# A change to a kernel

A Trainium2 kernel in Tile for eight cores. Each change is traced through the code before it is run; then its result is given, and at the end why.

## The inputs

From the reference program:

~~~python
D_MODEL = 1024
BATCH = 1
SEQ = 512
DEPTH = 1
CHUNK = 64
HEAD_DIM = 64
A_HEADS = 4
IDX_HEADS = 4
IDX_DIM = 64
TOPK_MAX = 256
A_QBLOCK = 64
B_HEADS = 4
B_PREV_CHUNKS = 8
B_REL_PAST = 256
B_REL_FUTURE = CHUNK - 1
B_REL_SIZE = B_REL_PAST + B_REL_FUTURE + 1
C_HEADS = 4
C_KV_HEADS = 2
WINDOW = 128
C_PREV_CHUNKS = WINDOW // CHUNK - 1
D_HEADS = 4
SB_QBLOCK = 128
T5_BUCKETS = 32
T5_MAX_DIST = 128
T5_HEADS = A_HEADS + C_HEADS
N_BRANCH = 4
BRANCH_WIDTH = 4 * HEAD_DIM
D_FF = -(-(8 * D_MODEL) // (3 * 256)) * 256
ALPHA = (2 * DEPTH) ** 0.25
BETA = (8 * DEPTH) ** -0.25
LN_EPS = 1e-5
NEG_INF = -1e30
IN_WIDTH = sum(IN_SIZES)
kernel_name = 'hybrid_chunk_streaming_block'
_drawn_inputs = setup_float32
def setup_float32(seed: int = 0) -> dict:
    key = jax.random.key(0)
    ks = jax.random.split(key, 14)
    def nrm(k, shape, scale):
        return jax.random.normal(k, shape, jnp.float32) * scale
    return {
        'x': nrm(ks[0], (BATCH, SEQ, D_MODEL), 1.0),
        'w_in': nrm(ks[1], (DEPTH, D_MODEL, IN_WIDTH), D_MODEL ** -0.5),
        'rel_bias_b': nrm(ks[2], (DEPTH, B_REL_SIZE, B_HEADS), 0.5),
        'sinks_c': nrm(ks[3], (DEPTH, C_HEADS), 1.0),
        'w_branch': nrm(ks[4], (DEPTH, N_BRANCH, BRANCH_WIDTH, D_MODEL), BETA * BRANCH_WIDTH ** -0.5),
        'w_out': nrm(ks[5], (DEPTH, D_MODEL, D_MODEL), BETA * D_MODEL ** -0.5),
        'ln_mix_g': 1.0 + nrm(ks[6], (DEPTH, D_MODEL), 0.02),
        'ln_mix_b': nrm(ks[7], (DEPTH, D_MODEL), 0.02),
        'w_ffn_in': nrm(ks[8], (DEPTH, D_MODEL, 2 * D_FF), D_MODEL ** -0.5),
        'w_ffn_out': nrm(ks[9], (DEPTH, D_FF, D_MODEL), BETA * D_FF ** -0.5),
        'ln_ffn_g': 1.0 + nrm(ks[10], (DEPTH, D_MODEL), 0.02),
        'ln_ffn_b': nrm(ks[11], (DEPTH, D_MODEL), 0.02),
        't5_table': nrm(ks[12], (T5_BUCKETS, T5_HEADS), 0.5),
    }
def setup_float32(seed=0):
    import zlib
    import numpy as np
    out = dict(_drawn_inputs(seed))
    spreads = {}
    factors = {'rel_bias_b': 5.977,
     'sinks_c': 22.656,
     'ln_mix_b': 2.751,
     'ln_ffn_g': 8.556,
     'ln_ffn_b': 8.278,
     't5_table': 3.354}
    for name, (base, spread) in spreads.items():
        noise = np.random.default_rng([zlib.crc32(name.encode()), seed]).standard_normal(out[name].shape)
        drawn = base * np.exp(spread * noise) if base else spread * noise
        out[name] = jnp.asarray(drawn.astype(out[name].dtype))
    for name, factor in factors.items():
        out[name] = (out[name] * factor).astype(out[name].dtype)
    return out
def setup_inputs():
    return {k: jnp.asarray(v).astype(jnp.bfloat16) for k, v in setup_float32(0).items()}
~~~

## The kernel

This version passes the check below.

~~~python
import math
import numpy as np
import ml_dtypes
from concourse import mybir
import concourse.bass as bass
from concourse.masks import make_identity
from concourse.kernels.custom_comms.mesh import (
    tile_mesh_allgather_device,
    tile_mesh_alltoall_device,
)
BF = mybir.dt.bfloat16
F = mybir.dt.float32
AF = mybir.ActivationFunctionType
OP = mybir.AluOpType
AX = mybir.AxisListType
ET = mybir.EngineType
G = [list(range(8))]
ALPHA = 2 ** 0.25
EPS = 1e-5
NEG = -1e30
ALLC = ("core_a", "core_b", "hbm")
def input_shard_spec():
    return {
        "x": (None, ALLC, None),
        "w_ffn_out": (None, ALLC, None),
    }
def _bucket(rel):
    n = np.abs(rel)
    large = 8 + (np.log(np.maximum(n, 1).astype(np.float32) / np.float32(8))
                 / np.float32(math.log(16.0)) * np.float32(8)).astype(np.int32)
    large = np.minimum(large, 15)
    return np.where(rel > 0, 16, 0) + np.where(n < 8, n, large)
def _tables():
    u = np.arange(1024)
    sel5 = np.zeros((32, 1024), np.float32)
    sel5[_bucket(np.clip(u - 511, -511, 511)), u] = 1
    k = np.arange(512)
    adm = np.zeros((8, 512), np.float32)
    cm = np.zeros((8, 128), np.float32)
    md = np.zeros((8, 128, 4, 64), np.float32)
    p = np.arange(128)
    for c in range(8):
        adm[c] = np.where(k < 64 * (c + 1), 0.0, NEG)
        for kt in range(4):
            md[c, :, kt, :] = np.where((kt * 128 + p)[:, None] < 64 * c + np.arange(64)[None, :], 0.0, NEG)
    cm[0, :64] = NEG
    sq = np.zeros((8, 128, 4, 64), np.float32)
    for c in range(8):
        for t in range(64):
            sq[c, 64 * (c % 2) + t, c // 2, t] = 0.125
    cst = np.zeros((5, 128, 128), np.float32)
    q = p % 64
    same = (q[:, None] == q[None, :])
    lo, hi = p < 64, p >= 64
    cst[0] = -1.0 * (p[:, None] >= p[None, :])
    cst[1] = same * lo[:, None] * NEG
    cst[2] = same * hi[:, None] * NEG
    cst[3] = same
    cst[4] = same & ~(lo[:, None] & hi[None, :])
    b = lambda a: np.ascontiguousarray(a.astype(ml_dtypes.bfloat16))
    return dict(sel5=b(sel5), adm=b(adm), cm=b(cm), md=b(md.reshape(8, 128, 256)), sq=b(sq.reshape(8, 128, 256)), cst=b(cst.transpose(1, 0, 2)))
def kernel(tc, ins, outs):
    nc = tc.nc
    x, w_in, wbr, wout = ins["x"], ins["w_in"], ins["w_branch"], ins["w_out"]
    wfi, wfo = ins["w_ffn_in"], ins["w_ffn_out"]
    out = outs[0]
    T = {n: nc.inline_tensor(a, name="tb_" + n) for n, a in _tables().items()}
    spid = nc.sync.partition_id()
    gpid = nc.gpsimd.partition_id()
    dma = nc.sync.dma_start
    mm, act, V_, P_, S_ = nc.tensor.matmul, nc.scalar.activation, nc.vector, nc.gpsimd, nc.scalar
    with tc.sbuf_pool(name="sb", bufs=1) as sb, tc.psum_pool(name="ps", bufs=8) as pp, \
            tc.tile_pool(name="dr", bufs=1, space=bass.MemoryType.DRAM) as dr, \
            tc.manual_schedule(engines={ET.PE, ET.Activation, ET.DVE, ET.Pool, ET.SP}):
        share = dict(og0="al0", og1="al1", x1_0="xT0", x1_1="xT1", zp="wg", sg0="rel", t2="th0", t1="th1")
        def st(shape, dt, name):
            return sb.tile(shape, dt, name=name, tag=share.get(name, name))
        def pt(shape, name, dt=F):
            return pp.tile(shape, dt, name=name, tag="ps")
        def wcols(t, c0, n):
            return t[0, :, bass.ds(c0, n)].rearrange("(k p) c -> p k c", p=128)
        def dep(a, b):
            tc.add_manual_dep(a.ins if hasattr(a, "ins") else a, (b.ins if hasattr(b, "ins") else b).name,
                              mybir.DependencyInfo(mybir.DependencyClass.Sync, mybir.DependencyReason.DATA), reason="dma order")
        class Exchange:
            def __init__(self, stream, shared):
                self.cm = tc.collective(replica_groups=G, shared_outs=shared, sems=len(shared), stream=stream)
                self.cc, self.i, self.n = self.cm.__enter__(), 0, len(shared)
            def send(self, o, i, rearrange=None):
                sem = self.cc.sems[self.i]
                pat = dict(rearrange=rearrange) if rearrange else dict(repeat="R p f -> S p R f")
                inc = self.cc.remote_dma_broadcast_einops(o, i, remote_sem=sem, **pat)
                self.cc.wait_inc(sem, inc, acquire=[o])
                self.i += 1
                if self.i == self.n:
                    self.cm.__exit__(None, None, None)
        wz = st([128, 512], BF, "wz")
        V_.memset(wz[:], 0.0)
        xc = st([128, 512], BF, "xc")
        for h in range(2):
            dma(out=xc[64 * h:64 * h + 64, :], in_=x[0, :, 512 * h:512 * h + 512])
        adma = nc.scalar.dma_start
        apid = nc.scalar.partition_id()
        wik = st([128, 8, 68], BF, "wik")
        dma(out=wik[:], in_=w_in[0, :, 1024:1092].rearrange("(k p) c -> p k c", p=128))
        wiq = st([128, 8, 256], BF, "wiq")
        dma(out=wiq[:], in_=w_in[0, :, 768:1024].rearrange("(k p) c -> p k c", p=128))
        lnr = st([128, 4, 512], BF, "lnr")
        V_.memset(lnr[:], 0.0)
        sel2 = st([128, 128], BF, "sel2")
        V_.memset(sel2[:], 0.0)
        V_.memset(sel2[0:1, 0:64], 1.0)
        V_.memset(sel2[32:33, 64:128], 1.0)
        adm2 = st([128, 256], BF, "adm2")
        for j in range(2):
            adma(out=adm2[64 * j:64 * j + 64, :],
                in_=T["adm"][bass.ds(apid, 1), 256 * j:256 * j + 256].broadcast_to([64, 256]))
        nc.scalar.preload_act_table_set("exp_and_others")
        sel5 = st([32, 1024], BF, "sel5")
        adma(out=sel5[:], in_=T["sel5"][:, :])
        t5 = st([32, 8], BF, "t5")
        adma(out=t5[:], in_=ins["t5_table"][:, :])
        rb = st([64, 5, 4], BF, "rb")
        adma(out=rb[:], in_=ins["rel_bias_b"][0, :, :].rearrange("(k p) c -> p k c", p=64))
        off4 = spid * 128 + 256 + 836 * ((spid + 6) // 8) + 512 * (spid // 4) + 256 * ((spid + 2) // 8)
        w4 = st([128, 8, 256], BF, "w4")
        def load_w4(hf):
            for g in range(2):
                i_ = dma(out=w4[:, 4 * hf:4 * hf + 4, 128 * g:128 * g + 128],
                         in_=w_in[0, 512 * hf:512 * hf + 512, bass.ds(off4 + 256 * g, 128)].rearrange("(k p) c -> p k c", p=128))
                if hf == 0 and g == 0:
                    dep(i_, i_ikc)
        xT = [st([128, 8, 4, 64], BF, f"xT{h}") for h in range(2)]
        xTf = [t[:].rearrange("p r k t -> p r (k t)") for t in xT]
        ikT = st([128, 8, 64], BF, "ikT")
        ident = st([128, 128], BF, "ident")
        make_identity(nc, ident[:])
        ex1 = Exchange("e1", [xTf[0], ikT[:], xTf[1]])
        iqz = st([128, 4, 64], BF, "iqz")
        P_.memset(iqz[:], 0.0)
        flip = st([128, 128], BF, "flip")
        P_.memset(flip[:], 0.0)
        P_.affine_select(out=flip[0:64, 0:64], in_=flip[0:64, 0:64], compare_op=OP.not_equal, fill=1.0, base=-63,
                         pattern=[[1, 64]], channel_multiplier=1)
        def warm(n, nm):
            p = pt([128, 512], "pwarm" + nm)
            for i in range(n):
                mm(p[:], lhsT=wz[:, 0:128], rhs=wz[:], start=True, stop=True)
        warm(4, "0")
        xcT = st([128, 8, 64], BF, "xcT")
        p = pt([128, 4, 2, 64], "pxT", BF)
        for k in range(4):
            nc.tensor.transpose(p[:, k, :, :].rearrange("p h t -> p (h t)"), xc[:, 128 * k:128 * k + 128], ident[:])
        V_.tensor_copy(xcT[:].rearrange("p (h k) t -> p k h t", h=2), p[:])
        V_.tensor_copy(flip[64:128, 64:128], flip[0:64, 0:64])
        ex1.send(xTf[0], xcT[:, 0:4, :].rearrange("p k t -> p (k t)"))
        pik = pt([128, 64], "pik")
        for k in range(8):
            for j in range(2):
                mm(pik[64 * j:64 * j + 64, :], lhsT=wik[:, k, 0:64], rhs=xcT[:, k, :], start=(k == 0), stop=(k == 7))
        ikc = st([128, 64], BF, "ikc")
        i_ikc = V_.tensor_copy(ikc[:], pik[:])
        ex1.send(ikT[:], ikc[:])
        ex1.send(xTf[1], xcT[:, 4:8, :].rearrange("p k t -> p (k t)"))
        al = [st([128, 8, 512], BF, f"al{m}") for m in range(2)]
        qr = st([96, 8, 64], BF, "qr")
        gT = st([128, 4, 8, 64], BF, "gT")
        gTx = gT[:].rearrange("p i (h m) t -> p (i h) m t", h=2)
        ex2 = Exchange("e2", [al[0][:], al[1][:], qr[:], gTx])
        admz = st([128, 512], BF, "admz")
        cmz = st([128, 128], BF, "cmz")
        ones = st([128, 128], BF, "ones")
        nones = st([128, 128], BF, "nones")
        ones1k = st([128, 128], BF, "ones1k")
        epst = st([128, 2], F, "epst")
        qz = {b: st([128, 2, 128], BF, "qz" + b) for b in "ABCD"}
        P_.memset(admz[:], 0.0)
        P_.memset(cmz[:], 0.0)
        P_.memset(nones[:], -1.0)
        P_.memset(ones[:], 1.0)
        P_.memset(ones1k[:], 1.0 / 1024)
        P_.memset(epst[:, 0:1], 0.0)
        P_.memset(epst[:, 1:2], EPS)
        for b in "DBCA":
            P_.memset(qz[b][:], 0.0)
        d1 = st([128, 128], BF, "d1")
        d2 = st([128, 128], BF, "d2")
        a_hi = float(np.float32(ml_dtypes.bfloat16(ALPHA)))
        a_lo = float(np.float32(ml_dtypes.bfloat16(ALPHA - a_hi)))
        P_.tensor_scalar(out=d1[:], in0=ident[:], scalar1=a_hi, scalar2=None, op0=OP.mult)
        P_.tensor_scalar(out=d2[:], in0=ident[:], scalar1=a_lo, scalar2=None, op0=OP.mult)
        warm(3, "00")
        piq = pt([128, 2, 64], "piq")
        for m in range(2):
            for k in range(8):
                mm(piq[:, m, :], lhsT=wiq[:, k, 128 * m:128 * m + 128], rhs=xcT[:, k, :], start=(k == 0), stop=(k == 7))
        for h2 in range(2):
            V_.tensor_copy(iqz[64 * h2:64 * h2 + 64, h2::2, :], piq[64 * h2:64 * h2 + 64, :, :])
        piw = pt([128, 4], "piw")
        for j in range(2):
            for k in range(8):
                mm(piw[64 * j:64 * j + 64, :], lhsT=xcT[:, k, :], rhs=wik[:, k, 64:68], start=(k == 0), stop=(k == 7))
        iw = st([128, 4], F, "iw")
        V_.tensor_copy(iw[:], piw[:])
        rel = st([128, 4, 256], F, "rel")
        S = st([128, 256], F, "S")
        for h in range(4):
            ps = pt([128, 256], f"psc{h}")
            for j in range(2):
                mm(ps[64 * j:64 * j + 64, :], lhsT=iqz[:, h, :], rhs=ikT[:, 4 * j:4 * j + 4, :], start=True, stop=True)
            act(out=rel[:, h, :], in_=ps[:], func=AF.Relu)
        for h in range(4):
            V_.scalar_tensor_tensor(out=S[:], in0=rel[:, h, :], scalar=iw[:, h:h + 1],
                                    in1=(adm2[:] if h == 0 else S[:]), op0=OP.mult, op1=OP.add)
        L = st([128, 128], F, "L")
        W = st([128, 256], F, "W")
        def topk(lo, hi):
            for it in range(lo, hi):
                V_.max(out=L[:, 8 * it:8 * it + 8], in_=(S if it == 0 else W)[:])
                if it < 15:
                    V_.match_replace(out=W[:], in_to_replace=L[:, 8 * it:8 * it + 8],
                                     in_values=(S if it == 0 else W)[:], imm_value=-3e38)
        ext5 = st([8, 1024], BF, "ext5")
        extb = st([4, 1024], BF, "extb")
        pe5 = [pt([8, 512], f"pe5{h}") for h in range(2)]
        for h in range(2):
            mm(pe5[h][:], lhsT=t5[:], rhs=sel5[:, 512 * h:512 * h + 512], start=True, stop=True)
        peb = pt([4, 320], "peb")
        for k in range(5):
            mm(peb[:, 256 - 64 * k:320 - 64 * k], lhsT=rb[:, k, :], rhs=flip[0:64, 0:64], start=True, stop=True)
        S_.copy(extb[:, 255:575], peb[:])
        S_.copy(ext5[:, 0:512], pe5[0][:])
        S_.copy(ext5[:, 512:1024], pe5[1][:])
        P_.tensor_copy(extb[:, 0:255], extb[:, 255:256].broadcast_to([4, 255]))
        P_.tensor_copy(extb[:, 575:1024], extb[:, 574:575].broadcast_to([4, 449]))
        wq = st([128, 8, 96], BF, "wq")
        load_w4(0)
        load_w4(1)
        for i, c0 in enumerate((0, 1092, 1860)):
            dma(out=wq[:, :, 32 * i:32 * i + 32], in_=wcols(w_in, spid * 32 + c0, 32))
        mneg = st([128, 4, 64], BF, "mneg")
        selq = st([128, 4, 64], BF, "selq")
        dma(out=selq[:], in_=T["sq"][bass.ds(spid, 1), :, :].rearrange("o p (k q) -> p (o k) q", k=4))
        dma(out=mneg[:], in_=T["md"][bass.ds(spid, 1), :, :].rearrange("o p (k q) -> p (o k) q", k=4))
        wg = st([128, 8, 512], BF, "wg")
        def load_wg(hf):
            return dma(out=wg[:, :, 256 * hf:256 * hf + 256], in_=wcols(w_in, spid * 512 + (3140 + 256 * hf), 256))
        load_wg(0)
        wb = st([128, 4, 2, 1024], BF, "wb")
        def load_wb(i):
            return dma(out=wb[:, i, :, :], in_=wbr[0, i, :, :].rearrange("(k p) c -> p k c", p=128))
        d5 = dr.tile([8, 1024], BF, name="d5")
        db = dr.tile([4, 1024], BF, name="db")
        dma(out=d5[:], in_=ext5[:])
        dma(out=db[:], in_=extb[:])
        dma(out=admz[0:1, :], in_=T["adm"][bass.ds(spid, 1), :])
        biA = st([128, 2, 512], BF, "biA")
        biB = st([128, 2, 512], BF, "biB")
        biC = st([128, 2, 128], BF, "biC")
        def load_bias(t, d, r0, u0, n):
            for h2 in range(2):
                a = d[r0 + h2:r0 + h2 + 1, u0:u0 + 8] if u0 is not None else d[r0 + h2:r0 + h2 + 1, bass.ds(448 - spid * 64, 8)]
                dma(out=t[64 * h2:64 * h2 + 64, :, :], in_=bass.AP(a.tensor, a.offset, [[1, 64], [2048, 2], [1, n]]))
        load_bias(biB, db, 0, None, 512)
        load_bias(biC, d5, 4, 384, 128)
        load_bias(biA, d5, 0, None, 512)
        dma(out=cmz[0:1, :], in_=T["cm"][bass.ds(spid, 1), :])
        snk = st([128, 2], BF, "snk")
        for h2 in range(2):
            dma(out=snk[64 * h2:64 * h2 + 64, :], in_=ins["sinks_c"][0:1, h2::2].broadcast_to([64, 2]))
        cst = st([128, 5, 128], BF, "cst")
        dma(out=cst[:], in_=T["cst"][:, :, :])
        ntri, ndup, m1, m2 = cst[:, 0, :], [cst[:, 1, :], cst[:, 2, :]], cst[:, 3, :], cst[:, 4, :]
        topk(0, 15)
        lnb = st([128, 4, 512], BF, "lnb")
        def ln_row(i):
            p = pt([128, 512], f"plnr{i}")
            mm(p[:], lhsT=sel2[:], rhs=lnr[:, i, :], start=True, stop=True)
            S_.copy(lnb[:, i, :], p[:])
        warm(2, "1")
        blk = [st([128, 512], BF, f"blk{m}") for m in range(2)]
        pb = [pt([128, 512], f"p4_{m}") for m in range(2)]
        for h in range(2):
            for k4 in range(4):
                k = 4 * h + k4
                mm(pb[0][:], lhsT=w4[:, k, 0:128], rhs=xT[h][:, :, k4, :], start=(k == 0), stop=(k == 7))
            for kt in range(4):
                for k4 in range(4):
                    k = 4 * h + k4
                    for j in range(2):
                        mm(pb[1][64 * j:64 * j + 64, 128 * kt:128 * kt + 128], lhsT=xT[h][:, 2 * kt + j, k4, :],
                           rhs=w4[:, k, 128:256], start=(k == 0 and kt == 0), stop=(k == 7 and kt == 3))
        S_.copy(blk[0][:], pb[0][:])
        ex2.send(al[0][:], blk[0][:])
        i_b1 = S_.copy(blk[1][:], pb[1][:])
        ex2.send(al[1][:], blk[1][:])
        pq = pt([96, 512], "pqq")
        for k in range(8):
            mm(pq[:], lhsT=wq[:, k, :], rhs=xT[k // 4][:, :, k % 4, :], start=(k == 0), stop=(k == 7))
        qs = st([96, 512], BF, "qs")
        S_.mul(qs[:], pq[:], 0.125)
        ex2.send(qr[:], qs[:].rearrange("p (s t) -> p s t", s=8), "R p S t -> S p R t")
        load_wg(1)
        i_ = load_wb(3)
        dep(i_, i_b1)
        for i in (1, 2, 0):
            load_wb(i)
        alf = [t[:].rearrange("p r t -> p (r t)") for t in al]
        def qz_D():
            p = pt([128, 2, 64], "pqD")
            for pr in range(2):
                for kt in range(4):
                    mm(p[:, pr, :], lhsT=al[1][:, 4 + pr, 128 * kt:128 * kt + 128], rhs=selq[:, kt, :],
                       start=(pr == 0 and kt == 0), stop=(pr == 1 and kt == 3))
            for h2 in range(2):
                S_.copy(qz["D"][64 * h2:64 * h2 + 64, :, 64 * h2:64 * h2 + 64], p[64 * h2:64 * h2 + 64, :, :])
        def qz_(b):
            bi = "ABC".index(b)
            for h2 in range(2):
                for hf in range(2):
                    r0 = 64 * h2 + 32 * hf
                    P_.tensor_copy(qz[b][r0:r0 + 32, :, 64 * h2:64 * h2 + 64], qr[32 * bi:32 * bi + 32, 2 * h2 + hf::4, :])
        kC = st([128, 2, 128], BF, "kC")
        vCT = st([128, 128], BF, "vCT")
        for kv in range(2):
            for h2 in range(2):
                P_.tensor_copy(kC[64 * h2:64 * h2 + 64, kv, :], alf[0][64 * kv:64 * kv + 64, bass.ds(gpid * 64 + (4 * 512 - 64), 128)])
        P_.tensor_copy(vCT[:], alf[0][:, bass.ds(gpid * 64 + (5 * 512 - 64), 128)])
        qz_("B")
        qz_("C")
        qz_("A")
        half = st([128, 128], F, "half")
        P_.tensor_scalar(out=half[:], in0=m1, scalar1=0.5, scalar2=None, op0=OP.mult)
        gt4 = st([128, 4, 512], BF, "gt4")
        th = [st([128, 512], F, f"th{i}") for i in range(2)]
        pg = {}
        def gate_mm(m, k0=0, k1=8):
            if k0 == 0:
                pg[m] = pt([128, 512], f"pg{m}")
            for k in range(k0, k1):
                mm(pg[m][:], lhsT=wg[:, k, 128 * m:128 * m + 128], rhs=xT[k // 4][:, :, k % 4, :], start=(k == 0), stop=(k == 7))
        def gate_act(m):
            act(out=th[m % 2][:], in_=pg[m][:], func=AF.Tanh, scale=0.5)
            if m < 2:
                return act(out=gt4[:, m, :], in_=th[m % 2][:], func=AF.Copy, scale=0.5, bias=0.5)
        def gate_fin(m, eng):
            return eng.tensor_scalar(out=gt4[:, m, :], in0=th[m % 2][:], scalar1=0.5, scalar2=0.5, op0=OP.mult, op1=OP.add)
        VC = st([128, 128], BF, "VC")
        oT = st([128, 4, 2, 64], BF, "oT")
        sp = [st([128, 4, 128], BF, f"sp{pr}") for pr in range(2)]
        aT = [st([128, 4, 128], BF, f"aT{pr}") for pr in range(2)]
        pD, plB, plA, pZ = {}, {}, {}, {}
        def d_z0(pr, nm, stop):
            p = pt([128, 4, 128], f"{nm}{pr}")
            mm(p[:].rearrange("p k (h q) -> p k h q", h=2), lhsT=ident[:],
               rhs=mneg[:].unsqueeze(2).broadcast_to([128, 4, 2, 64]), start=True, stop=False)
            for kt in range(4):
                mm(p[:, kt, :], lhsT=al[0][:, 6 + pr, 128 * kt:128 * kt + 128], rhs=qz["D"][:, pr, :], start=False,
                   stop=(stop and kt == 3))
            return p
        def b_logits(pr):
            plB[pr] = p = pt([128, 512], f"plB{pr}")
            mm(p[:], lhsT=flip[:], rhs=biB[:, pr, :], start=True, stop=False)
            mm(p[:], lhsT=ones[:], rhs=admz[:], start=False, stop=False)
            mm(p[:], lhsT=qz["B"][:, pr, :], rhs=al[0][:, 2 + pr, :], start=False, stop=True)
        def d_suf(pr):
            pD[pr] = p = d_z0(pr, "pD", False)
            for kt in range(4):
                for k3 in range(kt, 4):
                    mm(p[:, kt, :], lhsT=(ntri if k3 == kt else nones[:]), rhs=sp[pr][:, k3, :], start=False, stop=(kt == 3))
        for m in range(2):
            gate_mm(m)
            gate_act(m)
        def d_first(pr):
            pZ[pr] = d_z0(pr, "pZ", True)
            act(out=sp[pr][:], in_=pZ[pr][:], func=AF.Softplus)
        qz_D()
        d_first(0)
        topk(15, 16)
        L2 = st([64, 128], F, "L2")
        V_.tensor_scalar(out=L2[:], in0=L[64:128, :], scalar1=-1e29, scalar2=None, op0=OP.max)
        mx = st([64, 128], F, "mx")
        V_.tensor_tensor(out=mx[:], in0=L[0:64, :], in1=L2[:, ::-1], op=OP.max)
        thr = st([128, 1], F, "thr")
        V_.tensor_reduce(out=thr[0:64, :], in_=mx[:], axis=AX.X, op=OP.min)
        V_.tensor_copy(thr[64:128, :], thr[0:64, :])
        lt = st([128, 256], BF, "lt")
        eq = st([128, 256], BF, "eq")
        cnt = st([128, 2], F, "cnt")
        cntb = st([128, 2], BF, "cntb")
        V_.tensor_scalar(out=lt[:], in0=S[:], scalar1=thr[:], scalar2=0.0, op0=OP.is_lt, op1=OP.add, accum_out=cnt[:, 0:1])
        V_.tensor_scalar(out=eq[:], in0=S[:], scalar1=thr[:], scalar2=0.0, op0=OP.is_equal, op1=OP.add, accum_out=cnt[:, 1:2])
        V_.tensor_copy(cntb[:], cnt[:])
        d_first(1)
        nc.scalar.preload_act_table_set("exp_and_others")
        mxn, e = {}, {}
        rsm = {b: st([128, 2], F, "rsm" + b) for b in "ABC"}
        es = st([128, 2], F, "es")
        def rmax(p, nm, sink=None):
            m = st([128, 1], F, "mx" + nm)
            mxn[nm] = m[:]
            V_.tensor_reduce(out=m[:], in_=p, axis=AX.X, op=OP.max, negate=True)
            if sink is not None:
                V_.tensor_tensor(out=m[:], in0=m[:], in1=sink, op=OP.min)
        def expo(p, n, nm):
            e[nm] = st([128, n], BF, "e" + nm)
            act(out=e[nm][:], in_=p, func=AF.Exp, bias=mxn[nm], accum_out=rsm[nm[0]][:, int(nm[1]):int(nm[1]) + 1])
        def norm(b):
            if b == "C":
                V_.tensor_add(rsm[b][:], rsm[b][:], es[:])
            V_.reciprocal(rsm[b][:], rsm[b][:])
            for pr in range(2):
                V_.tensor_scalar(out=e[f"{b}{pr}"][:], in0=e[f"{b}{pr}"][:], scalar1=rsm[b][:, pr:pr + 1], scalar2=None, op0=OP.mult)
        nsnk = st([128, 2], F, "nsnk")
        V_.tensor_scalar(out=nsnk[:], in0=snk[:], scalar1=-1.0, scalar2=None, op0=OP.mult)
        b_logits(0)
        sc = st([128, 256], F, "sc")
        V_.tensor_tensor_scan(out=sc[:], data0=eq[:], data1=eq[:], initial=0.0, op0=OP.add, op1=OP.bypass)
        V_.tensor_tensor(out=sc[:], in0=sc[:], in1=eq[:], op=OP.mult)
        b_logits(1)
        pCl = pt([128, 2, 128], "plC")
        for pr in range(2):
            mm(pCl[:, pr, :], lhsT=flip[:], rhs=biC[:, pr, :], start=(pr == 0), stop=False)
            mm(pCl[:, pr, :], lhsT=ones[:], rhs=cmz[:], start=False, stop=False)
            mm(pCl[:, pr, :], lhsT=qz["C"][:, pr, :], rhs=kC[:, pr, :], start=False, stop=(pr == 1))
        for pr in range(2):
            plA[pr] = p = pt([128, 512], f"plA{pr}")
            mm(p[:], lhsT=flip[:], rhs=biA[:, pr, :], start=True, stop=False)
            mm(p[:], lhsT=qz["A"][:, pr, :], rhs=al[0][:, pr, :], start=False, stop=False)
        gate_mm(2, 0, 3)
        pc = pt([128, 1], "pcnt")
        mm(pc[:], lhsT=m1, rhs=cntb[:, 0:1], start=True, stop=False)
        mm(pc[:], lhsT=m2, rhs=cntb[:, 1:2], start=False, stop=True)
        lim = st([128, 1], F, "lim")
        V_.tensor_scalar(out=lim[:], in0=pc[:], scalar1=-384.0, scalar2=0.0, op0=OP.add, op1=OP.max)
        drop = st([128, 256], BF, "drop")
        V_.scalar_tensor_tensor(out=drop[:], in0=sc[:], scalar=lim[:], in1=lt[:], op0=OP.is_gt, op1=OP.add)
        gate_mm(2, 3, 8)
        gate_act(2)
        gate_fin(2, P_)
        rmax(plB[0][:], "B0")
        expo(plB[0][:], 512, "B0")
        rmax(plB[1][:], "B1")
        expo(plB[1][:], 512, "B1")
        mxC = st([128, 2], F, "mxC")
        V_.tensor_reduce(out=mxC[:], in_=pCl[:], axis=AX.X, op=OP.max, negate=True)
        V_.tensor_tensor(out=mxC[:], in0=mxC[:], in1=nsnk[:], op=OP.min)
        V_.tensor_tensor(out=es[:], in0=mxC[:], in1=nsnk[:], op=OP.subtract)
        for pr in range(2):
            mxn[f"C{pr}"] = mxC[:, pr:pr + 1]
        gate_mm(3, 0, 2)
        for pr in range(2):
            for j in range(2):
                mm(plA[pr][:, 256 * j:256 * j + 256], lhsT=ndup[j], rhs=drop[:], start=False, stop=(j == 1))
            rmax(plA[pr][:], f"A{pr}")
        gate_mm(3, 2, 8)
        gate_act(3)
        i_g3 = gate_fin(3, P_)
        ex2.send(gTx, gt4[:].rearrange("p m (s t) -> p m s t", s=8), "R p m S t -> S p R m t")
        for pr in range(2):
            expo(plA[pr][:], 512, f"A{pr}")
        for pr in range(2):
            d_suf(pr)
        act(out=aT[0][:], in_=pD[0][:], func=AF.Exp)
        for pr in range(2):
            expo(pCl[:, pr, :], 128, f"C{pr}")
        act(out=es[:], in_=es[:], func=AF.Exp)
        act(out=aT[1][:], in_=pD[1][:], func=AF.Exp)
        norm("B")
        norm("A")
        pVC = pt([128, 128], "pVC", BF)
        nc.tensor.transpose(pVC[:], vCT[:], ident[:])
        wo = st([128, 8, 1024], BF, "wo")
        for hf in range(4):
            i_ = dma(out=wo[:, 2 * hf:2 * hf + 2, :],
                     in_=wout[0, 256 * hf:256 * hf + 256, :].rearrange("(k p) c -> p k c", p=128))
            if hf == 0:
                for i, n in enumerate(("ln_mix_g", "ln_mix_b", "ln_ffn_g", "ln_ffn_b")):
                    for h in range(2):
                        dma(out=lnr[32 * h:32 * h + 1, i, :], in_=ins[n][:, 512 * h:512 * h + 512])
            if hf == 1:
                dep(i_, i_g3)
        wf1 = st([128, 2, 4, 736], BF, "wf1")
        wf2 = st([128, 3, 1024], BF, "wf2")
        def load_wf1(hf):
            for g in range(2):
                for h in range(2):
                    dma(out=wf1[:, hf, 2 * h:2 * h + 2, 384 * g:384 * g + 352],
                        in_=wfi[0, 512 * h + 256 * hf:512 * h + 256 * hf + 256, bass.ds(spid * 352 + 2816 * g, 352)]
                        .rearrange("(b p) c -> p b c", p=128))
            P_.tensor_copy(wf1[:, hf, :, 352:384], wf1[:, hf, :, 704:736])
        load_wf1(0)
        load_wf1(1)
        x1 = [st([128, 8, 2, 64], BF, f"x1_{h}") for h in range(4)]
        x1f = [t[:].rearrange("p r h t -> p r (h t)") for t in x1]
        ex3 = Exchange("e3", x1f)
        def branch_mm(i):
            p = pt([128, 8, 64], f"py{i}")
            for mt in range(8):
                for pr in range(2):
                    mm(p[:, mt, :], lhsT=wb[:, i, pr, 128 * mt:128 * mt + 128], rhs=oT[:, i, pr, :],
                       start=(pr == 0), stop=(pr == 1))
            return p
        yf = {i: st([128, 8, 64], BF, f"yf{i}") for i in (1, 2, 3)}
        ys = st([128, 8, 64], BF, "ys")
        eT = {}
        def tr_e(nm, n):
            p = pt([128, n // 128, 128], "pt" + nm, BF)
            for kt in range(n // 128):
                nc.tensor.transpose(p[:, kt, :], e[nm][:, 128 * kt:128 * kt + 128], ident[:])
            eT[nm] = st([128, n // 128, 128], BF, "eT" + nm)
            return p
        def pv(po, b, pr, src=None):
            for h2 in range(2):
                for kt in range(4):
                    mm(po[64 * h2:64 * h2 + 64, pr, :], lhsT=al[1][:, "AB?D".index(b) * 2 + pr, 128 * kt + 64 * h2:128 * kt + 64 * h2 + 64],
                       rhs=(eT[f"{b}{pr}"] if src is None else src)[:, kt, 64 * h2:64 * h2 + 64], start=(kt == 0), stop=(kt == 3))
        pB_ = [tr_e(f"B{pr}", 512) for pr in range(2)]
        pA_ = [tr_e(f"A{pr}", 512) for pr in range(2)]
        V_.tensor_copy(eT["B0"][:], pB_[0][:])
        S_.copy(eT["B1"][:], pB_[1][:])
        norm("C")
        V_.tensor_copy(eT["A0"][:], pA_[0][:])
        S_.copy(VC[:], pVC[:])
        poD = pt([128, 2, 64], "poD")
        for pr in range(2):
            pv(poD, "D", pr, aT[pr])
        V_.tensor_copy(oT[:, 3, :, :], poD[:])
        pc_ = [tr_e(f"C{pr}", 128) for pr in range(2)]
        for pr in range(2):
            V_.tensor_copy(eT[f"C{pr}"][:], pc_[pr][:])
        S_.copy(eT["A1"][:], pA_[1][:])
        poB = pt([128, 2, 64], "poB")
        for pr in range(2):
            pv(poB, "B", pr)
        V_.tensor_copy(oT[:, 1, :, :], poB[:])
        poC = pt([128, 2, 64], "poC")
        for pr in range(2):
            for h2 in range(2):
                mm(poC[64 * h2:64 * h2 + 64, pr, :], lhsT=VC[:, 64 * pr:64 * pr + 64],
                   rhs=eT[f"C{pr}"][:, 0, 64 * h2:64 * h2 + 64], start=True, stop=True)
        S_.copy(oT[:, 2, :, :], poC[:])
        py3 = branch_mm(3)
        V_.tensor_tensor(out=yf[3][:], in0=py3[:], in1=gT[:, 3, :, :], op=OP.mult)
        py1 = branch_mm(1)
        V_.tensor_tensor(out=yf[1][:], in0=py1[:], in1=gT[:, 1, :, :], op=OP.mult)
        V_.tensor_tensor(out=ys[:], in0=yf[3][:], in1=yf[1][:], op=OP.add)
        py2 = branch_mm(2)
        S_.copy(yf[2][:], py2[:])
        V_.tensor_tensor(out=yf[2][:], in0=yf[2][:], in1=gT[:, 2, :, :], op=OP.mult)
        V_.tensor_tensor(out=ys[:], in0=ys[:], in1=yf[2][:], op=OP.add)
        poA = pt([128, 2, 64], "poA")
        for pr in range(2):
            pv(poA, "A", pr)
        S_.copy(oT[:, 0, :, :], poA[:])
        nc.scalar.preload_act_table_set("sqrt_and_others")
        pz = pt([128, 512], "pzo")
        mm(pz[:], lhsT=d1[:], rhs=xc[:], start=True, stop=False)
        mm(pz[:], lhsT=d2[:], rhs=xc[:], start=False, stop=False)
        py0 = branch_mm(0)
        yf0 = st([128, 8, 64], BF, "yf0")
        yT = st([128, 8, 64], BF, "yT")
        for k0, k1 in ((0, 3), (3, 8)):
            V_.tensor_tensor(out=yf0[:, k0:k1, :], in0=py0[:, k0:k1, :], in1=gT[:, 0, k0:k1, :], op=OP.mult)
            V_.tensor_tensor(out=yT[:, k0:k1, :], in0=yf0[:, k0:k1, :], in1=ys[:, k0:k1, :], op=OP.add)
        ln_row(0)
        ln_row(1)
        for k in range(8):
            for h in range(2):
                mm(pz[64 * h:64 * h + 64, :], lhsT=yT[:, k, :], rhs=wo[:, k, 512 * h:512 * h + 512], start=False,
                   stop=(k == 7))
        def ln_stats(stats, n, nm):
            mv = st([128, 2], F, "mv" + nm)
            V_.bn_aggr(out=mv[:], in_=stats)
            pm = pt([128, 2], "pm" + nm)
            mm(pm[:], lhsT=half[:], rhs=mv[:], start=True, stop=True)
            if nm == "1":
                warm(6, "w3")
            av = st([128, 2], F, "av" + nm)
            V_.tensor_tensor(out=av[:], in0=pm[:], in1=epst[:], op=OP.add)
            var = st([128, 1], F, "var" + nm)
            act(out=var[:], in_=mv[:, 0:1], func=AF.Square, scale=-1.0, bias=av[:, 0:1])
            act(out=var[:], in_=var[:], func=AF.Sqrt, bias=av[:, 1:2])
            return av[:, 0:1], var
        ln_row(2)
        ln_row(3)
        bs1 = st([128, 6], F, "bs1")
        V_.bn_stats(out=bs1[:], in_=pz[:])
        mean, std = ln_stats(bs1[:], 1, "1")
        t1 = st([128, 512], F, "t1")
        rs1 = st([128, 1], F, "rs1")
        x1b = st([128, 512], BF, "x1b")
        for a in range(2):
            c = slice(256 * a, 256 * a + 256)
            V_.scalar_tensor_tensor(out=t1[:, c], in0=pz[:, c], scalar=mean, in1=lnb[:, 0, c], op0=OP.subtract, op1=OP.mult)
            if a == 0:
                V_.reciprocal(rs1[:], std[:])
            V_.scalar_tensor_tensor(out=x1b[:, c], in0=t1[:, c], scalar=rs1[:], in1=lnb[:, 1, c], op0=OP.mult, op1=OP.add)
            for b in range(2):
                c0 = 256 * a + 128 * b
                p = pt([128, 128], f"px1{a}{b}", BF)
                nc.tensor.transpose(p[:], x1b[:, c0:c0 + 128], ident[:])
                x1c = st([128, 128], BF, f"x1c{a}{b}")
                i_x1 = S_.copy(x1c[:], p[:])
                ex3.send(x1f[2 * a + b], x1c[:])
        warm(4, "w1")
        nc.scalar.preload_act_table_set("silu_and_others")
        i_ = dma(out=wf2[:, 0:2, :], in_=wfo[0, 0:256, :].rearrange("(k p) c -> p k c", p=128))
        dma(out=wf2[0:96, 2, :], in_=wfo[0, 256:352, :])
        dep(i_, i_x1)
        zrt = st([128, 4, 8, 2, 64], BF, "zr")
        zr = [zrt[:, q, :, :, :] for q in range(4)]
        ex4 = Exchange("e4", zr[:3] + [zr[3][:, :, h, :] for h in range(2)])
        x1l = st([128, 512], BF, "x1l")
        P_.tensor_scalar(out=t1[:], in0=t1[:], scalar1=rs1[:], scalar2=None, op0=OP.mult)
        P_.tensor_tensor(out=t1[:], in0=t1[:], in1=lnb[:, 1, :], op=OP.add)
        P_.tensor_tensor(out=x1l[:], in0=t1[:], in1=x1b[:], op=OP.subtract)
        hT = st([128, 3, 512], BF, "hT")
        MM = (128, 128, 96)
        c0 = {"x": 256, "y": 640, "g0": 0, "u0": 384, "g1": 128, "u1": 512}
        pf = {}
        for a in range(2):
            for n in ("x", "y", "g0", "u0", "g1", "u1"):
                if a == 0:
                    pf[n] = pt([128, 512], "pf" + n)
                for b in range(2):
                    for h in range(2):
                        first, last, rhs = a == 0 and b == 0, a == 1 and b == 1, x1[2 * a + b][:, :, h, :]
                        if n == "y":
                            mm(pf[n][64 * h:64 * h + 64, :], lhsT=wf1[:, a, 2 * h + b, 640:704], rhs=rhs, start=first, stop=last)
                        else:
                            mm(pf[n][:], lhsT=wf1[:, a, 2 * h + b, c0[n]:c0[n] + 128], rhs=rhs,
                               start=(first and h == 0), stop=(last and h == 1))
        ut = st([96, 512], F, "ut")
        sg = {m: st([128, 512], F, f"sg{m}") for m in (2, 0, 1)}
        act(out=sg[2][0:96, :], in_=pf["x"][0:96, :], func=AF.Silu)
        V_.tensor_copy(ut[64:96, :], pf["x"][96:128, :])
        V_.tensor_copy(ut[0:64, :], pf["y"][64:128, :])
        V_.tensor_tensor(out=ut[0:64, :], in0=pf["y"][0:64, :], in1=ut[0:64, :], op=OP.add)
        V_.tensor_tensor(out=hT[0:96, 2, :], in0=ut[:], in1=sg[2][0:96, :], op=OP.mult)
        for m in range(2):
            act(out=sg[m][:], in_=pf[f"g{m}"][:], func=AF.Silu)
            V_.tensor_tensor(out=hT[:, m, :], in0=pf[f"u{m}"][:], in1=sg[m][:], op=OP.mult)
        nc.scalar.preload_act_table_set("sqrt_and_others")
        po2 = {}
        def out_mm(mt, ms):
            if mt not in po2:
                po2[mt] = pt([128, 512], f"po2_{mt}")
            for m in ms:
                mm(po2[mt][:], lhsT=wf2[0:MM[m], m, 128 * mt:128 * mt + 128], rhs=hT[0:MM[m], m, :],
                   start=(m == 2), stop=(m == 1))
        out_mm(0, (2, 0))
        out_mm(4, (2, 0))
        out_mm(1, (2, 0))
        zpt = st([128, 4, 2, 512], BF, "zp")
        zp = [zpt[:, q, :, :] for q in range(4)]
        pz2 = {}
        for q in range(4):
            for h in range(2):
                mt = q + 4 * h
                out_mm(mt, (1,) if mt in (0, 4, 1) else (2, 0, 1))
                if h == 0:
                    S_.copy(zp[q][:, h, :], po2[mt][:])
                elif q < 3:
                    V_.tensor_copy(zp[q][:, h, :], po2[mt][:])
                else:
                    V_.tensor_copy(zp[q][:, h, 0:256], po2[mt][:, 0:256])
                    S_.copy(zp[q][:, h, 256:512], po2[mt][:, 256:512])
                if q == 3:
                    ex4.send(zr[q][:, :, h, :], zp[q][:, h, :].rearrange("p (s t) -> p s t", s=8), "R p S t -> S p R t")
            if q < 3:
                ex4.send(zr[q], zp[q].rearrange("p m (s t) -> p m s t", s=8), "R p m S t -> S p R m t")
        og = [st([128, 8, 256], BF, f"og{h}") for h in range(2)]
        ex5 = Exchange("e5", [og[0][:], og[1][:]])
        bs2 = st([128, 2, 6], F, "bs2")
        for q in range(4):
            a = q // 2
            if q % 2 == 0:
                pz2[a] = pt([128, 256], f"pz2{a}")
                mm(pz2[a][:], lhsT=d1[:], rhs=x1b[:, 256 * a:256 * a + 256], start=True, stop=False)
                mm(pz2[a][:], lhsT=d2[:], rhs=x1b[:, 256 * a:256 * a + 256], start=False, stop=False)
                mm(pz2[a][:], lhsT=d1[:], rhs=x1l[:, 256 * a:256 * a + 256], start=False, stop=False)
            o_ = pz2[a][:, 128 * (q % 2):128 * (q % 2) + 128]
            if q < 3:
                for r in range(8):
                    mm(o_, lhsT=zr[q][:, r, :, :], rhs=ident[:], start=False, stop=(q == 1 and r == 7))
            else:
                for h in range(2):
                    for r in range(8):
                        mm(o_[64 * h:64 * h + 64, :], lhsT=zr[q][:, r, h, :], rhs=ident[:], start=False, stop=(r == 7))
            if q % 2 == 1:
                V_.bn_stats(out=bs2[:, a, :], in_=pz2[a][:])
        mean, std = ln_stats(bs2[:], 2, "2")
        t2 = st([128, 512], F, "t2")
        rs2 = st([128, 1], F, "rs2")
        for a in range(2):
            ob = st([128, 256], BF, f"ob{a}")
            V_.scalar_tensor_tensor(out=t2[:, 256 * a:256 * a + 256], in0=pz2[a][:], scalar=mean, in1=lnb[:, 2, 256 * a:256 * a + 256],
                                    op0=OP.subtract, op1=OP.mult)
            if a == 0:
                V_.reciprocal(rs2[:], std[:])
            V_.scalar_tensor_tensor(out=ob[:], in0=t2[:, 256 * a:256 * a + 256], scalar=rs2[:], in1=lnb[:, 3, 256 * a:256 * a + 256],
                                    op0=OP.mult, op1=OP.add)
            ex5.send(og[a][:], ob[:])
            for h in range(2):
                c0 = 512 * h + 256 * a
                dma(out=out[0, :, c0:c0 + 256].rearrange("(r p) d -> p r d", p=64), in_=og[a][64 * h:64 * h + 64, :, :])
~~~

## The check

Each version is built for the chip and then run in the instruction-level simulator with its race detector on. The run must end, and the outputs must be finite and agree with the reference within bounds. A version can fail by a data race, a semaphore race, a deadlock, NaN or inf, wrong values, a read of memory that it has not written, or a refusal by the build. The simulator fills memory that was never written with NaN and refuses most reads of bytes that still belong to an earlier tile. Tile gives a tile its slot at its first write; tiles of one tag take their slots in the order in which the code first writes them, while other ready work may be reordered; a deadlock over slots is found when the kernel is built.

## Change 1, to the kernel above

~~~diff
--- before.py
+++ after.py
@@ -90,6 +90,7 @@
                 sem = self.cc.sems[self.i]
                 pat = dict(rearrange=rearrange) if rearrange else dict(repeat="R p f -> S p R f")
                 inc = self.cc.remote_dma_broadcast_einops(o, i, remote_sem=sem, **pat)
+                self.trig = self.cc.last_trigger
                 self.cc.wait_inc(sem, inc, acquire=[o])
                 self.i += 1
                 if self.i == self.n:
@@ -122,7 +123,8 @@
         adma(out=t5[:], in_=ins["t5_table"][:, :])
         rb = st([64, 5, 4], BF, "rb")
         adma(out=rb[:], in_=ins["rel_bias_b"][0, :, :].rearrange("(k p) c -> p k c", p=64))
-        off4 = spid * 128 + 256 + 836 * ((spid + 6) // 8) + 512 * (spid // 4) + 256 * ((spid + 2) // 8)
+        offq = spid * 128 + 836 * ((spid + 6) // 8) + 512 * (spid // 4)
+        off4 = offq + 256 + 256 * ((spid + 2) // 8)
         w4 = st([128, 8, 256], BF, "w4")
         def load_w4(hf):
             for g in range(2):
@@ -161,12 +163,10 @@
         ikc = st([128, 64], BF, "ikc")
         i_ikc = V_.tensor_copy(ikc[:], pik[:])
         ex1.send(ikT[:], ikc[:])
-        ex1.send(xTf[1], xcT[:, 4:8, :].rearrange("p k t -> p (k t)"))
         al = [st([128, 8, 512], BF, f"al{m}") for m in range(2)]
-        qr = st([96, 8, 64], BF, "qr")
+        qr = st([128, 8, 64], BF, "qr")
         gT = st([128, 4, 8, 64], BF, "gT")
         gTx = gT[:].rearrange("p i (h m) t -> p (i h) m t", h=2)
-        ex2 = Exchange("e2", [al[0][:], al[1][:], qr[:], gTx])
         admz = st([128, 512], BF, "admz")
         cmz = st([128, 128], BF, "cmz")
         ones = st([128, 128], BF, "ones")
@@ -195,7 +195,10 @@
             for k in range(8):
                 mm(piq[:, m, :], lhsT=wiq[:, k, 128 * m:128 * m + 128], rhs=xcT[:, k, :], start=(k == 0), stop=(k == 7))
         for h2 in range(2):
-            V_.tensor_copy(iqz[64 * h2:64 * h2 + 64, h2::2, :], piq[64 * h2:64 * h2 + 64, :, :])
+            i_iqz = V_.tensor_copy(iqz[64 * h2:64 * h2 + 64, h2::2, :], piq[64 * h2:64 * h2 + 64, :, :])
+        ex1.send(xTf[1], xcT[:, 4:8, :].rearrange("p k t -> p (k t)"))
+        dep(ex1.trig, i_iqz)
+        ex2 = Exchange("e2", [al[0][:], al[1][:], qr[:], gTx])
         piw = pt([128, 4], "piw")
         for j in range(2):
             for k in range(8):
@@ -220,6 +223,21 @@
                 if it < 15:
                     V_.match_replace(out=W[:], in_to_replace=L[:, 8 * it:8 * it + 8],
                                      in_values=(S if it == 0 else W)[:], imm_value=-3e38)
+        load_w4(0)
+        load_w4(1)
+        blk = [st([128, 512], BF, f"blk{m}") for m in range(2)]
+        pb = [pt([128, 512], f"p4_{m}") for m in range(2)]
+        def p4(h):
+            for k4 in range(4):
+                k = 4 * h + k4
+                mm(pb[0][:], lhsT=w4[:, k, 0:128], rhs=xT[h][:, :, k4, :], start=(k == 0), stop=(k == 7))
+            for kt in range(4):
+                for k4 in range(4):
+                    k = 4 * h + k4
+                    for j in range(2):
+                        mm(pb[1][64 * j:64 * j + 64, 128 * kt:128 * kt + 128], lhsT=xT[h][:, 2 * kt + j, k4, :],
+                           rhs=w4[:, k, 128:256], start=(k == 0 and kt == 0), stop=(k == 7 and kt == 3))
+        p4(0)
         ext5 = st([8, 1024], BF, "ext5")
         extb = st([4, 1024], BF, "extb")
         pe5 = [pt([8, 512], f"pe5{h}") for h in range(2)]
@@ -233,11 +251,8 @@
         S_.copy(ext5[:, 512:1024], pe5[1][:])
         P_.tensor_copy(extb[:, 0:255], extb[:, 255:256].broadcast_to([4, 255]))
         P_.tensor_copy(extb[:, 575:1024], extb[:, 574:575].broadcast_to([4, 449]))
-        wq = st([128, 8, 96], BF, "wq")
-        load_w4(0)
-        load_w4(1)
-        for i, c0 in enumerate((0, 1092, 1860)):
-            dma(out=wq[:, :, 32 * i:32 * i + 32], in_=wcols(w_in, spid * 32 + c0, 32))
+        wq = st([128, 8, 128], BF, "wq")
+        dma(out=wq[:], in_=wcols(w_in, offq, 128))
         mneg = st([128, 4, 64], BF, "mneg")
         selq = st([128, 4, 64], BF, "selq")
         dma(out=selq[:], in_=T["sq"][bass.ds(spid, 1), :, :].rearrange("o p (k q) -> p (o k) q", k=4))
@@ -277,27 +292,15 @@
             p = pt([128, 512], f"plnr{i}")
             mm(p[:], lhsT=sel2[:], rhs=lnr[:, i, :], start=True, stop=True)
             S_.copy(lnb[:, i, :], p[:])
-        warm(2, "1")
-        blk = [st([128, 512], BF, f"blk{m}") for m in range(2)]
-        pb = [pt([128, 512], f"p4_{m}") for m in range(2)]
-        for h in range(2):
-            for k4 in range(4):
-                k = 4 * h + k4
-                mm(pb[0][:], lhsT=w4[:, k, 0:128], rhs=xT[h][:, :, k4, :], start=(k == 0), stop=(k == 7))
-            for kt in range(4):
-                for k4 in range(4):
-                    k = 4 * h + k4
-                    for j in range(2):
-                        mm(pb[1][64 * j:64 * j + 64, 128 * kt:128 * kt + 128], lhsT=xT[h][:, 2 * kt + j, k4, :],
-                           rhs=w4[:, k, 128:256], start=(k == 0 and kt == 0), stop=(k == 7 and kt == 3))
+        p4(1)
         S_.copy(blk[0][:], pb[0][:])
         ex2.send(al[0][:], blk[0][:])
         i_b1 = S_.copy(blk[1][:], pb[1][:])
         ex2.send(al[1][:], blk[1][:])
-        pq = pt([96, 512], "pqq")
+        pq = pt([128, 512], "pqq")
         for k in range(8):
             mm(pq[:], lhsT=wq[:, k, :], rhs=xT[k // 4][:, :, k % 4, :], start=(k == 0), stop=(k == 7))
-        qs = st([96, 512], BF, "qs")
+        qs = st([128, 512], BF, "qs")
         S_.mul(qs[:], pq[:], 0.125)
         ex2.send(qr[:], qs[:].rearrange("p (s t) -> p s t", s=8), "R p S t -> S p R t")
         load_wg(1)
@@ -317,9 +320,7 @@
         def qz_(b):
             bi = "ABC".index(b)
             for h2 in range(2):
-                for hf in range(2):
-                    r0 = 64 * h2 + 32 * hf
-                    P_.tensor_copy(qz[b][r0:r0 + 32, :, 64 * h2:64 * h2 + 64], qr[32 * bi:32 * bi + 32, 2 * h2 + hf::4, :])
+                P_.tensor_copy(qz[b][64 * h2:64 * h2 + 64, :, 64 * h2:64 * h2 + 64], qr[64 * h2:64 * h2 + 64, 2 * bi:2 * bi + 2, :])
         kC = st([128, 2, 128], BF, "kC")
         vCT = st([128, 128], BF, "vCT")
         for kv in range(2):
~~~

### Trace

1. Hunks in order.
 - `send` gains `self.trig = self.cc.last_trigger`.
 - `off4` is split into `offq` plus the rest.
 - The third `ex1.send` (`xTf[1]`) and `ex2 = Exchange(...)` move below the `piq` copies. `dep(ex1.trig, i_iqz)` is added. `qr` goes from 96 to 128 partitions.
 - `load_w4`, `blk`, `pb` and a new function `p4` move up before `ext5`. `p4(0)` runs there, touching two PSUM banks of tag "ps".
 - `wq` goes from [128,8,96] with three DMAs to [128,8,128] with one.
 - `warm(2, "1")` (one "ps" tile) is removed, and `p4(1)` stands where the whole loop stood.
 - `pq` and `qs` become 128 partitions.
 - `qz_` reads `qr` by partition half and core pair.

2. `offq` values. The expression is `spid * 128 + 836 * ((spid + 6) // 8) + 512 * (spid // 4)`. Core 0: 0. Core 1: 128. Core 2: 256+836 = 1092. Core 3: 1220. Core 4: 512+836+512 = 1860. Core 5: 1988. Core 6: 768+836+512 = 2116. Core 7: 2244. The old `wq` starts were 0, 1092 and 1860, the three query blocks of 256 columns. So cores 0,1 hold block A, cores 2,3 hold B, cores 4,5 hold C. Cores 6 and 7 load columns nobody reads, ending at 2372, inside a matrix whose gate columns start at 3140. `off4` = `offq + 256 + 256 * ((spid + 2) // 8)` is the old sum regrouped: core 6 gives 2116+256+256 = 2628, as before.

3. Does the new `qz_` pick the same heads? Before: branch columns 32r..32r+31 came from core r. Target rows 64·h2+32·hf took cores 2·h2+hf and, for pr = 1, 4 more, so column 64·h2+32·hf+128·pr: head h2+2·pr. Now: core 2·bi+pr holds branch columns 128·pr..128·pr+127, and partition 64·h2+d is column 128·pr+64·h2+d, head 2·pr+h2. `qr[64*h2:64*h2+64, 2*bi:2*bi+2, :]` has shape [64,2,64], and so has `qz[b][64*h2:64*h2+64, :, 64*h2:64*h2+64]`. For bi=2, h2=1 it reads cores 4,5, partitions 64..127. The rows match head for head. Both operands are SBUF on GpSimd, partitions step by dim 0, start partitions 0 and 64.

4. Are all bytes of `qr` written? `wq` is filled for all 8 k and 128 columns by one DMA. `pq` is [128,512] fp32, one bank, `start=(k == 0)`. `qs` covers 128 rows through `S_.mul`. The send pattern "R p S t -> S p R t" is the one `ex4` uses on [128, 8, 64] tiles, so 128 partitions suit it. Each sender r fills `qr[:, r, :]` on 128 partitions. The increment is the one the call returns. Closed.

5. Space: `wq` grows from 1536 to 2048 bytes per partition; `qr` and `qs` keep their free sizes. Adding all tags, shared ones once, gives about 201,000 bytes against about 208 KiB = 212,992 usable on trn2, as the Trainium skill states on the SBUF page. That leaves about 12,000 bytes; 512 extra is not a concern.

6. The moved send. Can the trigger of `xTf[1]` wait for something behind it? `dep(a, b)` in its printed uses makes `a` wait on `b`: `dep(i_, i_ikc)` holds the load back. So the trigger waits for the second `i_iqz`. That copy needs `piq`, whose matmuls need `wiq` (an early SP load), `xcT` (made before the first send) and a slot; it also needs `P_.memset(iqz[:], 0.0)`, which stands before every send. None needs `xT[1]`. All cores run the same code, and `p4(1)`, the first reader of `xT[1]`, comes later. No cycle, whichever queue carries the trigger.

7. `last_trigger` belongs to the collective object, whose code is not printed. It is read directly after the broadcast, before `__exit__`, and a third value overwrites the earlier two, so `ex1.trig` denotes the third send's trigger. `dep` accepts an object with or without `.ins`. Nothing printed contradicts it; no verdict rests on it.

8. Does `ex2` still open only after `ex1` exits? `ex1` has three sends, `self.n` = 3, and the third exits. `Exchange("e2", ...)` follows directly. The Pool memsets that now lie inside `ex1` are local, and `ex2` likewise stays open over Pool work. `self.cc.sems[self.i]` gives indices 0, 1, 2 in the same order, each awaited separately, so no wait can be met by another send. First use of `al` and `qr` is far below. `xcT` is not rewritten before the delayed send reads it.

9. `p4(0)` before its data? It reads `w4` and `xT[0]`. `load_w4(0)` and `load_w4(1)` are printed just above it, and `xT[0]` was acquired by the first send's `wait_inc`. On SP the `w4` loads still precede `wq` and `d5`. `d5` waits for `ext5`, copied from `pe5`, which PE now issues after `p4(0)`; `p4(0)` waits only on loads ahead of `d5` and on the first exchange. No loop.

10. Accumulation across the gap. `pb[0]` starts at k=0 in `p4(0)` and stops at k=7 in `p4(1)`. `pb[1]`: `start=(k == 0 and kt == 0)` fires for j=0 on quadrants 0,1 and for j=1 on quadrants 2,3. Columns for kt=1..3 then find clear bits and overwrite at k=0, and add at k=1..7. Between halves PE writes `pe5` and `peb`, in other banks. By the PSUM page of the Trainium skill, `first_mm` clears only the bank it writes, so the partial sums survive. The nesting is that of the deleted loop (h, then kt, then k4, then j), so the bits behave the same.

11. Slots, eight banks. First-write order: pwarm0, pxT, pik, pwarm00, piq, piw, psc0..3, p4_0, p4_1, pe50, pe51, peb, pqq, pg0, pg1, pqD. Up to pg1 the reuse is eight back: p4_0 follows `pik`, released by `ikc`; p4_1 follows pwarm00, without readers; pe50 follows `piq`; pe51 follows `piw`; peb follows psc0; pqq follows psc1; pg0 and pg1 follow psc2 and psc3; pqD follows peb, which ACT copies into `extb` before it runs `S_.copy(blk[0][:], pb[0][:])`. Each release needs only earlier instructions. At most the two `pb` tiles, `pe5` twice, `peb` and a few score tiles are live together. Could the four score tiles plus these jam? 4+2+3 = 9, one over eight; yet `peb` or `pe51` merely waits for a Relu of `psc`, which ACT runs before it needs `pe5`. Closed.

12. Removed waits: the deleted warm-up wrote only a scratch bank with no reader. `dep(i_, i_b1)` still refers to the `blk[1]` copy, which stays below `p4(1)`. `blk` is written and sent as before.

13. Weighing: the values agree column for column, the banks free in order, and no wait points backwards. The riskiest access is the `qr` regrouping, closed by `2 * bi:2 * bi + 2` against `offq`; next is the early `p4(0)`, closed by the loads above it and its separate banks. The residual doubt is the unprinted `last_trigger`. The forecast is a pass.

Verdict before the run: it passes the check (chance of passing: 87 in 100).

### Result

The version passed the check.

## Why change 1 passed

A near version read memory that it had not written, or went out of bounds:

~~~text
concourse.bass_interp.WorkerFailure: Worker process crashed during simulation: 1 (exit code 1), 2 (exit code 1), 4 (exit code 1), 5 (exit code 1), 6 (exit code 1), 7 (exit code 1), 8 (exit code 1)
Worker 1 raised RuntimeError: Attempt to read data for sbuf tensor w4_135 (id: 16) accessed memory that's uninitialized
(The other workers' errors are in this exception's `raised`, and on stderr.)
~~~

From that version to this one:

~~~diff
--- before.py
+++ after.py
@@ -224,4 +224,6 @@
                     V_.match_replace(out=W[:], in_to_replace=L[:, 8 * it:8 * it + 8],
                                      in_values=(S if it == 0 else W)[:], imm_value=-3e38)
+        load_w4(0)
+        load_w4(1)
         blk = [st([128, 512], BF, f"blk{m}") for m in range(2)]
         pb = [pt([128, 512], f"p4_{m}") for m in range(2)]
@@ -251,6 +253,4 @@
         P_.tensor_copy(extb[:, 575:1024], extb[:, 574:575].broadcast_to([4, 449]))
         wq = st([128, 8, 128], BF, "wq")
-        load_w4(0)
-        load_w4(1)
         dma(out=wq[:], in_=wcols(w_in, offq, 128))
         mneg = st([128, 4, 64], BF, "mneg")
~~~

The easiest place to break was the early `p4(0)`, which now stands before the construction of `ext5`. It reads `w4[:, k, 0:128]` and `w4[:, k, 128:256]` for k = 0 to 3. Those bytes come only from `load_w4`, which in the kernel before the change was called after the copies into `ext5` and `extb`. The change also moves `load_w4(0)` and `load_w4(1)` above `p4(0)`, so the DMA writes are in the program before the first matmul that reads them, and Tile makes the read wait for them.

The near version differs only in those two calls: it leaves them just before the `wq` load, below `p4(0)`. A read with no earlier write has nothing to wait for, and its run stopped with "Attempt to read data for sbuf tensor w4_135 (id: 16) accessed memory that's uninitialized". The deciding rule comes from the code and this message: a dependency reaches back to writes already traced.

The other moved data keep their meaning. `offq` gives 0, 128, 1092, 1220, 1860 and 1988 on cores 0 to 5, which matches `2 * bi:2 * bi + 2` in `qz_`. The split sum in `pb` survives because the PSUM page limits a `first_mm` clear to its own bank and quadrants.

On a chip. No chip run of this version is shown, and a pass in the simulator leaves that open.

The trace in hindsight. The forecast was right. Step 9 decided it, closing the early read by the loads "printed just above it"; step 3 closed the query regrouping.

Step 11's list and its pairs hold: `ln_row` is only defined there, and pqD is the nineteenth tile of the list. Its "4+2+3 = 9" is right, but its next clause names one tile too many: by the same list `pe51` takes the slot of `piw`, released by the copy into `iw`, and only `peb` waits for a Relu. The conclusion stands.

Step 5's total was given without its addends. Steps 6 and 7 rested on the unprinted `last_trigger`; the pass settles that it builds and runs without deadlock in the simulator.

To carry over. When a matmul group is moved earlier in a Tile kernel, check that every DMA that fills its operands is also called earlier in the code, and that no other group starts meanwhile in the bank and quadrants of a PSUM sum left open.
